# A change to a kernel

A Trainium2 kernel in raw Bass. Each change is traced through the code before it is run; then its result is given, and at the end why.

## The inputs

From the reference program:

~~~python
D_MODEL = 1024
BATCH = 1
SEQ = 128
DEPTH = 2
DEC_BATCH = 1
DEC_SEQ = 512
PAST_LEN = 128
GRID_W = 64
N_BRANCH = 4
BRANCH_W = 256
CONV_W = 3
GQA_HEADS = 4
GQA_KV_HEADS = 2
GQA_GROUP = GQA_HEADS // GQA_KV_HEADS
GQA_HEAD_DIM = 64
RET_HEADS = 4
RET_KEY_DIM = 64
RET_VAL_DIM = 64
RET_CHUNK = 128
DIFF_HEADS = 4
DIFF_HEAD_DIM = 32
Q_BLOCK = 128
ROPE_THETA = 10000.0
EPS = 1e-6
GQA_Q_W = GQA_HEADS * GQA_HEAD_DIM
GQA_KV_W = GQA_KV_HEADS * GQA_HEAD_DIM
RET_QK_W = RET_HEADS * RET_KEY_DIM
RET_V_W = RET_HEADS * RET_VAL_DIM
DIFF_QK_W = DIFF_HEADS * 2 * DIFF_HEAD_DIM
DIFF_V_W = DIFF_HEADS * 2 * DIFF_HEAD_DIM
IN_WIDTHS = (
    BRANCH_W, BRANCH_W, BRANCH_W, BRANCH_W,
    GQA_Q_W, GQA_KV_W, GQA_KV_W, BRANCH_W,
    RET_QK_W, RET_QK_W, RET_V_W, BRANCH_W,
    DIFF_QK_W, DIFF_QK_W, DIFF_V_W, BRANCH_W,
)
IN_W = sum(IN_WIDTHS)
kernel_name = "hybrid_prefix_diffusion_step"
~~~

The reference program's inputs, by name, type and shape:

~~~text
x_prompt: float32 [1, 128, 1024]
x_sample: float32 [1, 512, 1024]
cache_gqa_k: float32 [1, 2, 128, 2, 64]
cache_gqa_v: float32 [1, 2, 128, 2, 64]
cache_diff_k: float32 [1, 2, 128, 4, 2, 32]
cache_diff_v: float32 [1, 2, 128, 4, 64]
state_ret: float32 [1, 2, 2, 4, 64, 64]
c: float32 [1, 1024]
c_ctx: float32 [1024]
w_ada: float32 [2, 1024, 3072]
b_ada: float32 [2, 3072]
norm_gain: float32 [2, 1024]
w_in: float32 [2, 1024, 3840]
conv_w: float32 [2, 3, 256]
gqa_q_gain: float32 [2, 64]
gqa_k_gain: float32 [2, 64]
ret_decay: float32 [2, 2, 4]
diff_lambda: float32 [2, 4, 32]
diff_norm_gain: float32 [2, 64]
w_branch: float32 [2, 4, 256, 1024]
w_mgate: float32 [2, 1024, 4096]
w_out: float32 [2, 1024, 1024]
final_gain: float32 [1024]
~~~

## The kernel

This version passes the check below. Parts that the changes do not touch are left out, as marked.

~~~python
import math
from contextlib import ExitStack
import concourse.bass as bass
import concourse.mybir as mybir
from concourse.alu_op_type import AluOpType as ALU
ACT = mybir.ActivationFunctionType
AX = mybir.AxisListType
F32 = mybir.dt.float32
F32R = mybir.dt.float32r
P = 128
DM = 1024
KT = DM // P
DEPTH = 2
NT = 5
TOK = NT * P
HALF = TOK // 2
GRID_W = 64
RAW = 2
EARLY = 4
CW = 256
WK = KT + 2
EPS = 1e-6
KEYS = 5 * P
CTX_KEYS = 5
O_SCALE = 2.0 ** -30
LAMBDA_INIT = [0.8 - 0.6 * math.exp(-0.3 * l) for l in range(DEPTH)]
A_BG, A_CG, A_IN, A_GATE = 0, 256, 512, 768
B_Q, B_KV, B_GATE = 1024, 1280, 1536
C_Q, C_K, C_V, C_GATE = 1792, 2048, 2304, 2560
D_Q, D_K, D_V, D_GATE = 2816, 3072, 3328, 3584
R_GAIN, R_BADA, R_CONV, R_CTX, R_C, R_END = 0, 16, 64, 76, 84, 92
C_ID, C_ONE, C_RF, C_GF, C_RB, C_GB, C_POS, C_HALF, C_END = 0, 128, 256, 384, 512, 640, 768, 772, 780
ROPE_B, ROPE_D = 4 * 2 * 64, 4 * 2 * 32
class Step:
    def __init__(self, kind, l=0, br="", t=0, h=0, n=0, kt=0, what="", part=0, comps=(), src="", col=0, branch=None,
                 c=0, blk=0, half=0, j=0, pi=0, dest="", b=0, k=0, q=0, of=None):
        self.of = of
        self.kind, self.l, self.br, self.t, self.h, self.n, self.kt = kind, l, br, t, h, n, kt
        self.what, self.part, self.comps, self.src, self.col, self.branch = what, part, comps, src, col, branch
        self.c, self.blk, self.half, self.j, self.pi, self.dest, self.b, self.k, self.q = c, blk, half, j, pi, dest, b, k, q
def spread(main, side):
    out, at = [], 0
    for i, m in enumerate(main):
        out += m
        upto = (i + 1) * len(side) // len(main)
        for s in side[at:upto]:
            out += s
        at = upto
    return out
def staged(rows):
    n = max(g for g, _, _ in rows) + 1
    out = [[] for _ in range(n)]
    for g, _, steps in sorted(rows, key=lambda r: (r[0], r[1])):
        out[g] += steps
    return out
def key_groups(l, br):
    rows = []
    for i, kt in enumerate([0, CTX_KEYS, 1, 2, 3, 4]):
        rows.append((i, 5, [Step("cat", l=l, br=br, what="k", kt=kt)]))
        rows.append((i + 1, 0, [Step("turn", l=l, br=br, what="k", kt=kt)]))
    return staged(rows)
# ... lines 62 to 110 left out
def make_plan():
    plan = []
    n_chunk = [0]
    def chunk(l, src, col, branch=None):
        c = Step("load", l=l, n=n_chunk[0], src=src, col=col, branch=branch)
        n_chunk[0] += 1
        return c
    def pieces(c):
        return [Step("split", l=c.l, n=c.n, part=i, of=c) for i in range(4 if c.branch is None else 5)]
    early = [Step("asplit", l=0, c=c, q=1) for c in range(8)]
    later = [(0, c) for c in range(8, 12)] + [(1, c) for c in range(12)]
    for l in range(DEPTH):
        phases = []
        def tok(src, col, dest):
            c = chunk(l, src, col)
            return c, [[Step("ztok", l=l, n=c.n, t=t, dest=dest)] for t in range(NT)]
        def feat(col, dest):
            c = chunk(l, "w_in", col)
            return c, [[Step("zfeat", l=l, n=c.n, blk=b, half=h, dest=dest)] for b in range(2) for h in range(2)]
        def gates(i, pi, q):
            c = chunk(l, "w_mgate", i * DM + q * CW, branch=i)
            return c, [[Step("gate", l=l, n=c.n, blk=b, half=h),
                        Step("branch", l=l, n=c.n, blk=b, half=h, j=2 * q + b, pi=pi)]
                       for b in range(2) for h in range(2)]
        p1 = [tok("w_in", D_K, "dk"), tok("w_in", D_Q, "dq")]
# ... lines 136 to 147 left out
        def units(ch):
            out = []
            for c, us in ch:
                for k, u in enumerate(us):
                    out += [[("chunk", c, 2, 1)] * (k == 0) + [Step("pass", l=l, n=c.n, q=0, of=u[0])], [Step("pass", l=l, n=c.n, q=1, of=u[0])], u]
            return out
        def pair(two):
            (ck, _), (cq, _) = two
            k, q = units(two[:1]), units(two[1:])
            k[0][0], q[0] = ("chunk", ck, 1, 1), q[0][1:]
            q[9] = [("chunk", cq, 1, 1)] + q[9]
            kt, qt = ([sum(x[3 * t:3 * t + 3], []) for t in range(NT)] for x in (k, q))
            out = [kt[0]]
            for t in range(NT - 1):
                out += [kt[t + 1], qt[t]]
            return out + [qt[NT - 1]]
        body = []
        u = units(p1)
        flat = lambda groups: [s for g in groups for s in g]
        if l == 0:
            for c in range(8):
                body += [early[c]] + [Step("hstat", l=l, t=c - 1)] * (1 <= c < 6) + [Step("xscale", l=l, t=c - 2)] * (2 <= c < 7)
                body += ([Step("adat", l=0, c=c - 1)] if c else []) + [Step("ada", l=0, c=c, of=early[c])]
            body += [Step("adat", l=0, c=7), Step("scales", l=l), p1[0][0], *pieces(p1[0][0]), Step("hturn", l=l, t=0), Step("hturn", l=l, t=1)]
        pr = pair(p1[:2])
        for i, unit in enumerate(pr):
            body += unit
            if i % 2 == 0 and 2 + i // 2 < NT and (l == 0 or 2 + i // 2 >= 3):
                t = 2 + i // 2
                body += [Step("xscale", l=l, t=t + 1)] * (l > 0 and t + 1 < NT) + [Step("hturn", l=l, t=t)]
        body += [Step("decays")] * (l == 0)
        u = units(pa)
        for t in range(1, NT):
            u[2 * t - 1] = u[2 * t - 1] + [Step("vec", l=l, br="D", t=t, part=1)]
        if l == 0:
            for i in range(4 * DEPTH):
                u[8 + 2 * i] = u[8 + 2 * i] + [Step("mask", l=i // 4, h=i % 4)]
# ... lines 185 to 255 left out
    return number(out)
def number(plan):
    n = dict.fromkeys(("big", "big_act", "out", "bk", "tg", "tp", "hturn", "to", "sc", "maps", "exps", "rscore",
                       "adat", "pieces", "raw", "pow", "es", "head", "comb", "cat", "hstat", "ysplit", "msplit", "mod",
                       "qturn", "kdecay", "qdecay", "ada", "asplit", "vec", "bkd"), 0)
    raw_total = [0] * EARLY
    chunk_used = {}
    pieces_of, es_turn, head_to, qslot_sc, last_big = {}, {}, {}, {}, {}
    raws, comb_of, v_tiles = {}, {}, {}
    for s in plan:
        k = s.kind
        s.before = dict(n)
        if k in ("load", "asplit"):
            s.raw = n["raw"]
            s.slot = s.raw % (EARLY if k == "asplit" and s.q == 1 else RAW)
            s.last = raws.get(s.slot)
            raws[s.slot] = s
            raw_total[s.slot] += 32 if k == "load" and s.branch is not None else 16
            s.raw_target = raw_total[s.slot]
            n["raw"] += 1
            if k == "asplit":
                s.a = n["asplit"]
                n["asplit"] += 1
        if k == "split":
            s.rows = (2 * s.part, 2 * s.part + 2)
            s.used = chunk_used.get(s.n - 2)
            n["pieces"] += 1
            s.of.last_piece = s.piece = n["pieces"]
            pieces_of[s.n] = n["pieces"]
        if k == "ada":
            s.a = n["ada"]
            n["ada"] += 1
            assert s.of.a == s.a
        if k in ("ztok", "zfeat", "gate", "out"):
            s.big = n["big"]
            s.bank = s.big % 2
            s.pieces = pieces_of[s.n]
            s.bank_free = last_big.get(s.bank)
            n["big"] += 1
            chunk_used[s.n] = (n["big"], chunk_used.get(s.n, (0, 0))[1])
            if k == "out":
                n["out"] += 1
                last_big[s.bank] = ("out", n["out"])
            else:
# ... lines 300 to 396 left out
        if s.kind in ("oturn", "rout"):
# ... lines 398 to 408 left out
        if s.kind in ("hstat", "ystat"):
# ... lines 410 to 413 left out
def build(nc, t_in, t_out, x_mid, gate_rows):
    plan = make_plan()
    ctx = ExitStack()
    with ctx:
        def sb(name, shape, dt=F32):
            return ctx.enter_context(nc.sbuf_tensor(name, shape, dt))
        def bank(name, cols=512):
            return ctx.enter_context(nc.psum_tensor(name, [P, cols], F32))
        def sem(name):
            return ctx.enter_context(nc.semaphore(name))
        h_hi = sb("h_hi", [P, KT, TOK], F32R)
        h_lo = sb("h_lo", [P, KT, TOK], F32R)
        w_raw = sb("w_raw", [P, RAW, WK, CW])
        w_hi = sb("w_hi", [P, 2, WK, CW], F32R)
        w_lo = sb("w_lo", [P, 2, WK, CW], F32R)
        merged = sb("merged", [P, KT, TOK])
        za = sb("za", [P, NT, 512])
        zv = sb("zv", [P, NT + 1, 256])
        k_stack = sb("k_stack", [P, 8, 6 * P], F32R)
        q_stack = sb("q_stack", [P, 2, 4, P], F32R)
        work = sb("work", [P, 4 * TOK + 2 * TOK + 1024])
        y_hi = sb("y_hi", [P, 2, TOK], F32R)
        y_lo = sb("y_lo", [P, 2, TOK], F32R)
        gy = sb("gy", [P, 2, TOK])
        tg = sb("tg", [P, 2, HALF])
        ra = sb("ra", [P, 512])
        rb = sb("rb", [P, 512])
# ... lines 441 to 445 left out
        rope_b = sb("rope_b", [P, 4, 2, 64])
        rope_d = sb("rope_d", [P, 4, 2, 32])
        cols = sb("cols", [P, R_END])
        cond_w = sb("cond_w", [P, 2 * KT + 32])
        mod = sb("mod", [P, DEPTH, 24, 2])
        gs = sb("gs", [P, KT, 2])
        qk_gain = sb("qk_gain", [P, DEPTH, 2, 64])
        d_gain = sb("d_gain", [P, DEPTH, 64])
        neg_lam = sb("neg_lam", [P, DEPTH])
        lg = sb("lg", [P, DEPTH, 2, 4])
# ... lines 456 to 468 left out
        ident, ones = cst[:, 0:P], cst[:, P:2 * P]
        E, PT, CAT = 0, 4 * TOK, 6 * TOK
        catb = work[:, CAT:CAT + 1024]
        x_res = [za[:, 0:2, :].rearrange("p a b -> p (a b)"), za[:, 2:4, :].rearrange("p a b -> p (a b)"),
                 zv[:, 0:4, :].rearrange("p a b -> p (a b)"), work[:, E:E + 1024],
                 work[:, E + 1024:E + 2048]]
        gate_bc = work[:, PT:PT + 2048].rearrange("p (c n) -> p c n", c=2)
        final_gain = merged[:, 0:2, :].rearrange("p a b -> p (a b)")[:, 0:DM]
        mflat = merged[:, :, :].rearrange("p a b -> p (a b)")
        x_scaled = lambda l, t: mflat[:, (t % 2) * DM:(t % 2 + 1) * DM] if l else x_res[t]
        def raw_slot(i):
            return w_raw[:, i, 0:KT, :] if i < RAW else mflat[:, KT * CW * (i - RAW):KT * CW * (i - RAW + 1)].rearrange("p (k n) -> p k n", k=KT)
        def raw_rows(s):
            a, b = s.rows
            return raw_slot(s.of.slot)[:, a:b, :] if b <= KT else w_raw[:, s.of.slot, a:b, :]
        hf = [mflat[:, 2 * DM:3 * DM], mflat[:, 3 * DM:4 * DM]]
        squares = mflat[:, 4 * DM:5 * DM]
        cond = cond_w[:, 0:2 * KT].rearrange("p (k c) -> p k c", c=2)
# ... lines 487 to 489 left out
        shape_c = work[:, PT:PT + C_HALF - C_RF]
# ... lines 491 to 498 left out
        G = [bank("G0"), bank("G1")]
        BK = bank("BK")
        S = bank("S", 1024)
        TP = bank("TP", 1024)
        TO = bank("TO")
# ... lines 504 to 506 left out
        ada_used = sem("ada_used")
        mask_exp, mask_done = sem("mask_exp"), sem("mask_done")
        params_in, consts_in, cache_in = sem("params_in"), sem("consts_in"), sem("cache_in")
        x_in, xr_in = [sem(f"x_in{t}") for t in range(NT)], sem("xr_in")
        state_in, gain_in = sem("state_in"), sem("gain_in")
        hi_done, lo_done = sem("hi_done"), sem("lo_done")
        big_done, big_evac, out_evac = sem("big_done"), sem("big_evac"), sem("out_evac")
        bk_done, bk_evac, tg_used = sem("bk_done"), sem("bk_evac"), sem("tg_used")
        tp_done, tp_evac, h_half = sem("tp_done"), sem("tp_evac"), sem("h_half")
        to_done, to_evac = sem("to_done"), sem("to_evac")
        sc_done, max_ready, exp_done, sm_done, comb_done = sem("sc_done"), sem("max_ready"), sem("exp_done"), sem("sm_done"), sem("comb_done")
        cat_hi, cat_lo = sem("cat_hi"), sem("cat_lo")
        pow_ask, pow_done = sem("pow_ask"), sem("pow_done")
        sq_done, xs_done = sem("sq_done"), sem("xs_done")
        hh_done, hl_done = sem("hh_done"), sem("hl_done")
        y_ready, yh_done, yl_done = sem("y_ready"), sem("yh_done"), sem("yl_done")
        mh_done, ml_done = sem("mh_done"), sem("ml_done")
        onorm_done = sem("onorm_done")
        kdec_done, qdec_done, scan_done = sem("kdec_done"), sem("qdec_done"), sem("scan_done")
        gate_out, gate_in = sem("gate_out"), sem("gate_in")
        x_added, x_new, stored, cache_out = sem("x_added"), sem("x_new"), [sem(f"stored{t}") for t in range(NT)], sem("cache_out")
        y_stored = sem("y_stored")
        dve_step, act_step = sem("dve_step"), sem("act_step")
        setup_act, setup_dve, setup_pe, mod_done = sem("setup_act"), sem("setup_dve"), sem("setup_pe"), sem("mod_done")
        vec_done = sem("vec_done")
        x_tile = lambda l, t: (x_mid[t * P:(t + 1) * P, :] if l else
                               t_in["x_prompt"][0] if t == 0 else t_in["x_sample"][0, (t - 1) * P:t * P, :])
# ... lines 534 to 545 left out
        def raw_chunk(s):
            w = t_in["w_ada" if s.kind == "asplit" else s.src][s.l]
            col = s.c * CW if s.kind == "asplit" else s.col
            return w[:, col:col + CW].rearrange("(k p) c -> p k c", p=P)
        block = ctx.enter_context(nc.Block())
        @block.sync
        def _(sp):
            sp.dma_start(table[R_CTX:R_C, :], t_in["c_ctx"].rearrange("(r c) -> r c", c=P)).then_inc(tables_in, 16)
            sp.dma_start(table[R_C:R_END, :], t_in["c"].rearrange("b (r c) -> (b r) c", c=P)).then_inc(tables_in, 16)
            sp.dma_start(cst[:, :], t_in["consts"][:, 0:256]).then_inc(tables_in, 16)
            sp.dma_start(table[R_GAIN:R_BADA, :], t_in["norm_gain"].rearrange("l (r c) -> (l r) c", c=P)).then_inc(tables_in, 16)
            sp.dma_start(table[R_BADA:R_CONV, :], t_in["b_ada"].rearrange("l (r c) -> (l r) c", c=P)).then_inc(tables_in, 16)
            sp.dma_start(table[R_CONV:R_CTX, :], t_in["conv_w"].rearrange("l k (r c) -> (l k r) c", c=P)).then_inc(tables_in, 16)
            sp.dma_start(small[:, :], t_in["consts"][:, C_HALF:C_END]).then_inc(small_in, 16)
            for s in plan:
                if s.kind in ("load", "asplit"):
                    if s.last and s.last.kind == "load":
                        sp.wait_ge(lo_done, s.last.last_piece)
                    elif s.last:
                        sp.wait_ge(ada_used, s.last.a + 1)
                    sp.dma_start(raw_slot(s.slot), raw_chunk(s)).then_inc(raw_in[s.slot], 16)
                    if s.kind == "load" and s.branch is not None:
                        q = (s.col % DM)
                        sp.dma_start(w_raw[:, s.slot, KT:WK, :],
                                     t_in["w_branch"][s.l, s.branch][:, q:q + CW].rearrange("(k p) c -> p k c", p=P)
                                     ).then_inc(raw_in[s.slot], 16)
                if s.kind == "ynorm":
                    sp.wait_ge(x_new, 2 * s.t + s.part + 1)
                    half = slice(512 * s.part, 512 * s.part + 512)
                    sp.dma_start(y_tile(s.t)[:, half], x_res[s.t][:, half]).then_inc(y_stored, 16)
            sp.wait_ge(y_stored, 32 * NT)
        @block.gpsimd
        def _(pool):
            for t in range(2):
                pool.dma_start(x_res[t], x_tile(0, t)).then_inc(x_in[t], 16)
            for t in range(2, NT):
                pool.dma_start(x_res[t], x_tile(0, t)).then_inc(x_in[t], 16)
            pool.wait_ge(small_in, 16)
            for s in plan:
                if s.kind == "hstat":
                    if s.t == 0:
                        if s.l > 0:
                            pool.wait_ge(to_done, s.before["to"])
                        pool.dma_start(kc[:, :], t_in["cache_diff_k"][0, s.l].rearrange("t h c d -> t (h c d)")).then_inc(cache_in, 16)
                        pool.dma_start(zv[:, NT, :], t_in["cache_diff_v"][0, s.l].rearrange("t h d -> t (h d)")).then_inc(cache_in, 16)
                if s.kind == "ztok" and s.t == 0:
                    if s.dest in ("dk", "dv"):
# ... lines 593 to 597 left out
                    if s.dest == "bkv":
                        pool.wait_ge(to_done, s.before["to"])
                        pool.wait_ge(cat_lo, s.before["cat"])
                        pool.dma_start(kc[:, 0:P], t_in["cache_gqa_k"][0, s.l].rearrange("t h d -> t (h d)")).then_inc(cache_in, 16)
                        pool.dma_start(zv[:, NT, 0:P], t_in["cache_gqa_v"][0, s.l].rearrange("t h d -> t (h d)")).then_inc(cache_in, 16)
                        pool.wait_ge(big_evac, s.before["big_act"] + 1)
                        pool.dma_start(t_out["gqa_v"][0, s.l].rearrange("t h d -> t (h d)"), zv[:, 0, 0:P]).then_inc(cache_out, 16)
                    if s.dest == "ck":
                        pool.wait_ge(tp_done, s.before["tp"])
                        for d, (c, p0) in enumerate([(0, 0), (3, 64)]):
                            pool.dma_start(states[p0:p0 + 64, c, :, :], t_in["state_ret"][0, s.l, d].rearrange("h k v -> k h v")).then_inc(state_in, 16)
                if s.kind == "vec" and s.br == "B":
                    if s.part == 0:
# ... lines 611 to 669 left out
        def cat_source(s):
            if s.what == "k":
                return kc[:, :] if s.kt == 0 else za[:, 0 if s.kt == CTX_KEYS else s.kt, 256:512]
            return za[:, s.t, 128 * s.part:128 * s.part + 128] if s.br == "D" else za[:, s.t, 0:256]
        def cat_tile(s):
            return s.t if s.what == "q" else 0 if s.kt == CTX_KEYS else s.kt
        def e_slot(i):
            return work[:, E + (i % 4) * TOK:E + (i % 4 + 1) * TOK]
        def p_slot(i):
            return work[:, PT + (i % 2) * TOK:PT + (i % 2 + 1) * TOK]
        def y_source(br):
            return merged[:, 2:4, :] if br == "A" else gy[:, :, :]
        A_SLOT = {"bg": 0, "cg": 2, "in": 4, "agate": 6}
        @block.scalar
        def _(act):
            steps = [0]
            def after(ins):
                steps[0] += 1
                ins.then_inc(act_step, 1)
                act.wait_ge(act_step, steps[0])
            act.wait_ge(cols_ready, 1)
            nc.scalar.activation(tanh_c, cols[:, R_CTX:R_END], ACT.Tanh, scale=0.5).then_inc(tanh_done, 1)
            act.dma_start(shape_c, t_in["consts"][:, C_RF:C_HALF]).then_inc(consts_in, 16)
            act.dma_start(lg[:, :, :, :].rearrange("p l a h -> p (l a h)"),
                          t_in["ret_decay"].rearrange("l a h -> (l a h)").partition_broadcast(P)).then_inc(params_in, 16)
            act.dma_start(rb[:, 0:256], t_in["diff_lambda"].rearrange("l a d -> (l a d)").partition_broadcast(P)).then_inc(params_in, 16)
            act.dma_start(qk_gain[:, :, 0, :], t_in["gqa_q_gain"].partition_broadcast(P)).then_inc(params_in, 16)
            act.dma_start(qk_gain[:, :, 1, :], t_in["gqa_k_gain"].partition_broadcast(P)).then_inc(params_in, 16)
            act.dma_start(d_gain[:, :, :], t_in["diff_norm_gain"].partition_broadcast(P)).then_inc(params_in, 16)
            act.dma_start(rope_b[:, :, :, :], t_in["rope_b"].rearrange("p (t a n) -> p t a n", t=4, a=2)).then_inc(consts_in, 16)
            act.dma_start(rope_d[:, :, :, :], t_in["rope_d"].rearrange("p (t a n) -> p t a n", t=4, a=2)).then_inc(consts_in, 16)
            for s in plan:
                k = s.kind
                if k == "decays":
                    act.wait_ge(setup_dve, 1)
                    after(nc.scalar.activation(ra[:, 0:16], ra[:, 0:16], ACT.Exp, scale=-1.0))
                    nc.scalar.activation(ra[:, 16:32], ra[:, 0:16], ACT.Ln, bias=1.0).then_inc(setup_act, 1)
                    nc.scalar.activation(e_sum[:, 0:4], msq[:, 0:4], ACT.Exp).then_inc(setup_act, 1)
                elif k == "mask":
# ... lines 709 to 717 left out
                    for d in range(2):
                        nc.scalar.activation(decay[:, P * (2 * (i % 2) + d):P * (2 * (i % 2) + d + 1)],
                                             rel[:, 2 * d, :], ACT.Exp, scale=lg[:, s.l, d, s.h:s.h + 1]).then_inc(mask_exp, 1)
                if k == "split":
                    act.wait_ge(raw_in[s.of.slot], s.of.raw_target)
                    if s.n >= 2:
                        for done, count in zip((big_done, bk_done), s.used):
                            if count:
                                act.wait_ge(done, count)
                    a, b = s.rows
                    nc.scalar.activation(w_hi[:, s.n % 2, a:b, :], raw_rows(s), ACT.Copy).then_inc(hi_done, 1)
                elif k == "hstat":
                    if s.l == 0:
                        act.wait_ge(x_in[s.t], 16)
                        if s.t:
                            act.wait_ge(sq_done, s.t)
                        nc.scalar.activation(squares, x_res[s.t], ACT.Square, accum_out=ssum[:, s.t:s.t + 1]).then_inc(sq_done, 1)
                elif k == "out":
                    act.wait_ge(x_added, s.before["out"] + 1)
                    act.wait_ge(ml_done, NT * (s.l + 1))
                    act.wait_ge(sq_done, NT + s.before["out"])
                    nc.scalar.activation(squares[:, 0:CW], x_res[s.t][:, s.q * CW:(s.q + 1) * CW], ACT.Square,
                                         accum_out=qsum[:, s.t, s.q:s.q + 1]).then_inc(sq_done, 1)
                elif k == "hturn":
                    act.wait_ge(mod_done, s.l + 1)
                    act.wait_ge(tp_done, s.tp + 1)
                    done = s.l * NT + s.t
                    if done >= 2:
                        act.wait_ge(hl_done, done - 1)
                    if s.l > 0:
                        act.wait_ge(ml_done, NT * s.l)
                    c = 0 if s.t == 0 else 1
                    for kt in range(4):
                        ins = nc.scalar.activation(hf[s.t % 2][:, kt * P:(kt + 1) * P], TP[:, kt * P:(kt + 1) * P], ACT.Identity,
                                                   scale=gs[:, kt, c:c + 1], bias=mod[:, s.l, kt, c:c + 1])
                    ins.then_inc(tp_evac, 1)
                    act.wait_ge(tp_evac, s.tp + 1)
                    act.wait_ge(h_half, done + 1)
                    if s.big0:
                        act.wait_ge(big_done, s.big0)
                    nc.scalar.activation(h_hi[:, :, s.t * P:(s.t + 1) * P], hf[s.t % 2].rearrange("p (k n) -> p k n", k=KT),
                                         ACT.Copy).then_inc(hh_done, 1)
                elif k in ("ztok", "zfeat", "gate"):
                    g = G[s.bank]
# ... lines 762 to 857 left out
        def _(dve):
            steps = [0]
            def after(*ins):
                for i in ins:
                    i.then_inc(dve_step, 1)
                steps[0] += len(ins)
                dve.wait_ge(dve_step, steps[0])
            V = nc.vector
            def ask_rstd(s, src, m, width, scratch, eps=EPS):
                after(V.tensor_tensor(scratch, src, src, ALU.mult))
                dve.wait_ge(pow_done, s.pow - 1)
                after(V.tensor_reduce(msq[:, 0:m], scratch, AX.X, ALU.add))
                V.tensor_scalar(st[:, 0:m], msq[:, 0:m], 1.0 / width, eps, ALU.mult, ALU.add).then_inc(pow_ask, 1)
# ... lines 871 to 881 left out
            for s in plan:
                k = s.kind
                if k == "decays":
# ... lines 885 to 895 left out
                    for l in range(DEPTH):
                        after(V.tensor_scalar(neg_lam[:, l:l + 1], e_sum[:, 2 * l + 1:2 * l + 2], LAMBDA_INIT[l], None, ALU.subtract))
                        after(V.tensor_tensor(neg_lam[:, l:l + 1], neg_lam[:, l:l + 1], e_sum[:, 2 * l:2 * l + 1], ALU.subtract))
                    V.tensor_tensor(lgf, lgf, ra[:, 16:32], ALU.subtract).then_inc(setup_dve, 1)
                    dve.wait_ge(setup_dve, 2)
                elif k == "mask":
# ... lines 902 to 904 left out
                    after(V.tensor_tensor(f, f, rel[:, 1, :], ALU.mult), V.tensor_tensor(b, b, rel[:, 3, :], ALU.mult))
                    V.tensor_tensor(mask[:, s.l, s.h, :], f, b, ALU.add).then_inc(mask_done, 1)
                if k == "split":
                    a, b = s.rows
                    dve.wait_ge(hi_done, s.piece)
                    V.tensor_tensor(w_lo[:, s.n % 2, a:b, :], raw_rows(s), w_hi[:, s.n % 2, a:b, :].bitcast(F32), ALU.subtract).then_inc(lo_done, 1)
                if k == "ada":
                    dve.wait_ge(ada_used, s.a + 1)
                    dve.wait_ge(to_done, s.before["to"])
                    V.tensor_copy(ada_rows[:, :], BK[:, 0:CW]).then_inc(bk_evac, 1)
                elif k == "adat":
                    dve.wait_ge(to_done, s.to + 1)
                    b0 = R_BADA + 24 * s.l + 2 * s.c
                    m = mod[:, s.l, 2 * s.c:2 * s.c + 2, :]
                    after(V.tensor_reduce(m, TO[:, 0:2 * P].rearrange("p (b j r) -> p b r j", b=2, j=4)[:, :, 0:2, :], AX.X, ALU.add))
                    V.tensor_tensor(m, m, cols[:, b0:b0 + 2].unsqueeze(2).broadcast_to([P, 2, 2]), ALU.add).then_inc(to_evac, 1)
                elif k == "scales":
                    dve.wait_ge(to_evac, s.before["to"])
                    if s.l == 0:
                        dve.wait_ge(ada_used, s.before["ada"])
                    if s.l > 0:
                        dve.wait_ge(hh_done, NT * s.l)
                    V.scalar_tensor_tensor(out=gs[:, :, :], in0=mod[:, s.l, KT:2 * KT, :], scalar=1.0,
                                           in1=cols[:, R_GAIN + KT * s.l:R_GAIN + KT * (s.l + 1)].unsqueeze(2).broadcast_to([P, KT, 2]),
                                           op0=ALU.add, op1=ALU.mult).then_inc(mod_done, 1)
                elif k == "hstat":
                    dve.wait_ge(pow_done, s.pow - 1)
                    if s.l == 0:
                        dve.wait_ge(sq_done, s.t + 1)
                    else:
                        dve.wait_ge(sq_done, 4 * NT * s.l + s.t + 1)
                        after(V.tensor_reduce(ssum[:, s.t:s.t + 1], qsum[:, s.t, :], AX.X, ALU.add))
                    V.tensor_scalar(st[:, s.t:s.t + 1], ssum[:, s.t:s.t + 1], 1.0 / DM, EPS, ALU.mult, ALU.add).then_inc(pow_ask, 1)
                elif k == "xscale":
                    dve.wait_ge(pow_done, s.pow)
                    if s.l > 0 and s.xs_free:
                        dve.wait_ge(tp_done, s.xs_free)
                    if s.l > 0:
                        dve.wait_ge(ml_done, NT * s.l)
                        dve.wait_ge(mh_done, NT * s.l)
                    V.tensor_scalar(x_scaled(s.l, s.t), x_res[s.t], rs[:, s.t:s.t + 1], None, ALU.mult).then_inc(xs_done, 1)
                elif k == "hturn":
                    dve.wait_ge(tp_done, s.tp + 1)
                    dve.wait_ge(mod_done, s.l + 1)
                    done = s.l * NT + s.t
                    if done >= 2:
                        dve.wait_ge(hh_done, done - 1)
                        dve.wait_ge(hl_done, done - 1)
                    c = 0 if s.t == 0 else 1
                    for kt in range(4, KT):
                        ins = V.tensor_scalar(hf[s.t % 2][:, kt * P:(kt + 1) * P], TP[:, kt * P:(kt + 1) * P], gs[:, kt, c:c + 1],
                                              mod[:, s.l, kt, c:c + 1], ALU.mult, ALU.add)
                    ins.then_inc(h_half, 1)
                    dve.wait_ge(hh_done, done + 1)
                    V.tensor_tensor(h_lo[:, :, s.t * P:(s.t + 1) * P], hf[s.t % 2].rearrange("p (k n) -> p k n", k=KT),
                                    h_hi[:, :, s.t * P:(s.t + 1) * P].bitcast(F32), ALU.subtract).then_inc(hl_done, 1)
                elif k == "zfeat" and s.dest in ("gate", "agate"):
                    half = slice(s.half * HALF, (s.half + 1) * HALF)
# ... lines 963 to 1157 left out
                elif k == "ystat":
                    dve.wait_ge(pow_done, s.pow - 1)
                    dve.wait_ge(sq_done, 4 * NT * DEPTH + s.t + 1)
                    after(V.tensor_reduce(ssum[:, s.t:s.t + 1], qsum[:, s.t, :], AX.X, ALU.add))
                    V.tensor_scalar(st[:, s.t:s.t + 1], ssum[:, s.t:s.t + 1], 1.0 / DM, EPS, ALU.mult, ALU.add).then_inc(pow_ask, 1)
                elif k == "ynorm":
                    dve.wait_ge(pow_done, s.pow)
# ... lines 1165 to 1169 left out
        def _(pe):
            mm = nc.tensor.matmul
            def tp_free(s):
                if s.tp:
                    pe.wait_ge(tp_evac, s.tp)
                if s.tp_h:
                    pe.wait_ge(h_half, s.tp_h)
            pe.wait_ge(tables_in, 16 * 6)
            nc.tensor.transpose(TP[:, 0:R_END], table[0:R_END, :], ident[0:R_END, 0:R_END]).then_inc(setup_pe, 1)
            pe.wait_ge(cond_ready, 1)
            for s in plan:
                k = s.kind
                if k in ("pass", "ztok", "zfeat", "gate", "out"):
                    i = s.q if k == "pass" else 2
                    if k == "pass":
                        s = s.of
                        k = "main"
                    if i == 0 and s.bank_free:
                        pe.wait_ge(big_evac if s.bank_free[0] == "act" else out_evac, s.bank_free[1])
                    if s.kind == "ztok" and s.dest in ("dk", "dq"):
                        pe.wait_ge(hl_done, NT * s.l + s.t + 1)
                    elif s.kind == "out":
                        pe.wait_ge(ml_done, NT * s.l + s.t + 1)
                    else:
                        pe.wait_ge(hl_done, NT * (s.l + 1))
                    w = s.n % 2
                    pe.wait_ge(hi_done, s.pieces)
                    token = s.kind in ("ztok", "out")
                    g = G[s.bank]
                    if token:
                        t = slice(s.t * P, (s.t + 1) * P)
                        order = [(h_hi, w_hi), (h_lo, w_hi), (h_hi, w_lo)]
                    else:
                        half = slice(s.half * HALF, (s.half + 1) * HALF)
                        c = slice(s.blk * P, (s.blk + 1) * P)
                        order = [(w_hi, h_hi), (w_hi, h_lo), (w_lo, h_hi)]
                    a, b = order[i]
                    if i == 2:
                        pe.wait_ge(lo_done, s.pieces)
                    for kt in range(KT):
                        first, last = i == 0 and kt == 0, i == 2 and kt == KT - 1
                        if token:
                            ins = mm(g[:, 0:CW], a[:, kt, t], b[:, w, kt, :], start=first, stop=last)
                        else:
                            ins = mm(g[:, 0:HALF], a[:, w, kt, c], b[:, kt, half], start=first, stop=last)
                    if i == 2:
                        ins.then_inc(big_done, 1)
                if k == "branch":
# ... lines 1218 to 1229 left out
                if k == "ada":
                    if s.bk_evac:
                        pe.wait_ge(bk_evac, s.bk_evac)
                    if s.bk_tg:
                        pe.wait_ge(tg_used, s.bk_tg)
                    pe.wait_ge(raw_in[s.of.slot], s.of.raw_target)
                    raw = raw_slot(s.of.slot)
                    for kt in range(KT):
                        r = 32 * (kt % 4)
                        ins = mm(BK[r:r + 32, 0:CW], cond_w[:, 2 * kt:2 * kt + 32], raw[:, kt, :], start=kt < 4, stop=kt >= 4, tile_position=(0, r))
                    ins.then_inc(ada_used, 1)
                elif k == "adat":
                    if s.to:
# ... lines 1243 to 1245 left out
                        ins = nc.tensor.transpose(TO[:, b * P:(b + 1) * P], ada_rows[:, b * P:(b + 1) * P], ident)
                    ins.then_inc(to_done, 1)
                elif k == "hturn":
                    tp_free(s)
                    pe.wait_ge(xs_done, s.l * NT + s.t + 1)
                    for kt in range(KT):
                        ins = nc.tensor.transpose(TP[:, kt * P:(kt + 1) * P], x_scaled(s.l, s.t)[:, kt * P:(kt + 1) * P], ident)
                    ins.then_inc(tp_done, 1)
                elif k == "turn":
                    tp_free(s)
                    pe.wait_ge(cat_lo, s.cat)
                    for i in range(8 if (s.what, s.br) == ("k", "D") else 4):
                        ins = nc.tensor.transpose(TP[:, i * P:(i + 1) * P], catb[:, i * P:(i + 1) * P], ident)
                    ins.then_inc(tp_done, 1)
                elif k == "map":
                    if s.sc_exp:
                        pe.wait_ge(exp_done, s.sc_exp)
                    if s.sc_sm:
                        pe.wait_ge(sm_done, s.sc_sm)
                    pe.wait_ge(tp_evac, s.q_need)
                    for i, comp in enumerate(s.comps):
                        if s.t == 0:
# ... lines 1268 to 1343 left out
INS = ["x_prompt", "x_sample", "cache_gqa_k", "cache_gqa_v", "cache_diff_k", "cache_diff_v", "state_ret", "c", "c_ctx",
       "w_ada", "b_ada", "norm_gain", "w_in", "conv_w", "gqa_q_gain", "gqa_k_gain", "ret_decay", "diff_lambda",
       "diff_norm_gain", "w_branch", "w_mgate", "w_out", "final_gain"]
OUTS = [("y_prompt", (1, P, DM)), ("y_sample", (1, 4 * P, DM)), ("gqa_k", (1, DEPTH, P, 2, 64)), ("gqa_v", (1, DEPTH, P, 2, 64)),
# ... lines 1348 to 1368 left out
def kernel(**inputs):
# ... lines 1370 to 1375 left out
    t_in = {n: nc.dram_tensor("in_" + n, a.shape, F32, kind="ExternalInput").ap() for n, a in arrays.items()}
    t_out = {n: nc.dram_tensor("out_" + n, shape, F32, kind="ExternalOutput").ap() for n, shape in OUTS}
    x_mid = nc.dram_tensor("x_mid", (NT * P, DM), F32, kind="Internal").ap()
    gate_rows = nc.dram_tensor("gate_rows", (DEPTH, 2, DM), F32, kind="Internal").ap()
# ... lines 1380 to 1383 left out
~~~

## The check

Each version is built for the chip and then run in the instruction-level simulator with its race detector on. The run must end, and the outputs must be finite and agree with the reference within bounds. A version can fail by a data race, a semaphore race, a deadlock, NaN or inf, wrong values, a read of memory that it has not written, or a refusal by the build. The simulator fills memory that was never written with NaN and refuses most reads of bytes that still belong to an earlier tile. The race detector takes semaphore waits and drains, with what follows from them, as order. Queue order serves between TensorE's matmuls and transposes, except in the row-tile case below; on another engine it does not order a compute instruction's write after an earlier compute instruction's read, whatever the distance. It also counts as data races, when nothing orders them, two engines on one PSUM bank and 32-partition quadrant, reads included; two matmuls from different row tiles of one tiling mode into one bank and quadrant; and two Pool instructions in which different Q7 cores both read or both write the same 16 partitions, the cores being counted from each operand's start partition. A wait on an engine's compute instruction covers its earlier compute instructions. Most reads of SBUF or PSUM bytes last written under another tensor's name are refused, padding included.

## Change 1, to the kernel above

~~~diff
--- before.py
+++ after.py
@@ -117,7 +117,8 @@
         return c
     def pieces(c):
         return [Step("split", l=c.l, n=c.n, part=i, of=c) for i in range(4 if c.branch is None else 5)]
-    early = [Step("asplit", l=0, c=c, q=1) for c in range(8)]
+    order = [0, 4, 1, 5, 2, 6, 3, 7]
+    early = [Step("asplit", l=0, c=c, q=1) for c in order]
     later = [(0, c) for c in range(8, 12)] + [(1, c) for c in range(12)]
     for l in range(DEPTH):
         phases = []
@@ -165,16 +166,24 @@
         u = units(p1)
         flat = lambda groups: [s for g in groups for s in g]
         if l == 0:
-            for c in range(8):
-                body += [early[c]] + [Step("hstat", l=l, t=c - 1)] * (1 <= c < 6) + [Step("xscale", l=l, t=c - 2)] * (2 <= c < 7)
-                body += ([Step("adat", l=0, c=c - 1)] if c else []) + [Step("ada", l=0, c=c, of=early[c])]
-            body += [Step("adat", l=0, c=7), Step("scales", l=l), p1[0][0], *pieces(p1[0][0]), Step("hturn", l=l, t=0), Step("hturn", l=l, t=1)]
+            def quarter(j):
+                return [Step("adat", l=0, c=order[2 * j + 1]), Step("scales", l=0, part=j), Step("hquarter", l=0, part=j)]
+            for i, c in enumerate(order):
+                body += [early[i]] + [Step("hstat", l=0, t=i - 1)] * (i in (1, 2)) + [Step("xscale", l=0, t=i - 2)] * (i in (2, 3))
+                body += [Step("hturn", l=0, t=0)] * (i == 3)
+                if i % 2:
+                    body += [Step("adat", l=0, c=order[i - 1])]
+                elif i:
+                    body += quarter(i // 2 - 1)
+                body += [Step("ada", l=0, c=c, of=early[i])] + [Step("xfirst", l=0, t=i - 3)] * (i >= 5)
+            body += quarter(3) + [p1[0][0], *pieces(p1[0][0]), Step("hturn", l=0, t=1), Step("hstat", l=0, t=2), Step("xscale", l=0, t=2)]
         pr = pair(p1[:2])
         for i, unit in enumerate(pr):
             body += unit
             if i % 2 == 0 and 2 + i // 2 < NT and (l == 0 or 2 + i // 2 >= 3):
                 t = 2 + i // 2
                 body += [Step("xscale", l=l, t=t + 1)] * (l > 0 and t + 1 < NT) + [Step("hturn", l=l, t=t)]
+                body += [Step("hstat", l=l, t=t + 1), Step("xscale", l=l, t=t + 1)] * (l == 0 and t + 1 < NT)
         body += [Step("decays")] * (l == 0)
         u = units(pa)
         for t in range(1, NT):
@@ -259,7 +268,7 @@
                        "adat", "pieces", "raw", "pow", "es", "head", "comb", "cat", "hstat", "ysplit", "msplit", "mod",
                        "qturn", "kdecay", "qdecay", "ada", "asplit", "vec", "bkd"), 0)
     raw_total = [0] * EARLY
-    chunk_used = {}
+    chunk_used, first_piece = {}, {}
     pieces_of, es_turn, head_to, qslot_sc, last_big = {}, {}, {}, {}, {}
     raws, comb_of, v_tiles = {}, {}, {}
     for s in plan:
@@ -281,6 +290,8 @@
             s.used = chunk_used.get(s.n - 2)
             n["pieces"] += 1
             s.of.last_piece = s.piece = n["pieces"]
+            if s.part == 0:
+                first_piece[s.n] = n["pieces"] - 1
             pieces_of[s.n] = n["pieces"]
         if k == "ada":
             s.a = n["ada"]
@@ -290,6 +301,7 @@
             s.big = n["big"]
             s.bank = s.big % 2
             s.pieces = pieces_of[s.n]
+            s.piece0 = first_piece[s.n] if s.n not in chunk_used else None
             s.bank_free = last_big.get(s.bank)
             n["big"] += 1
             chunk_used[s.n] = (n["big"], chunk_used.get(s.n, (0, 0))[1])
@@ -429,7 +441,9 @@
         merged = sb("merged", [P, KT, TOK])
         za = sb("za", [P, NT, 512])
         zv = sb("zv", [P, NT + 1, 256])
+        k_at = nc.sbuf_base
         k_stack = sb("k_stack", [P, 8, 6 * P], F32R)
+        early_raw = nc.alloc_sbuf_tensor_at("early_raw", [P, EARLY - RAW, KT, CW], F32, offset=k_at)
         q_stack = sb("q_stack", [P, 2, 4, P], F32R)
         work = sb("work", [P, 4 * TOK + 2 * TOK + 1024])
         y_hi = sb("y_hi", [P, 2, TOK], F32R)
@@ -477,7 +491,7 @@
         mflat = merged[:, :, :].rearrange("p a b -> p (a b)")
         x_scaled = lambda l, t: mflat[:, (t % 2) * DM:(t % 2 + 1) * DM] if l else x_res[t]
         def raw_slot(i):
-            return w_raw[:, i, 0:KT, :] if i < RAW else mflat[:, KT * CW * (i - RAW):KT * CW * (i - RAW + 1)].rearrange("p (k n) -> p k n", k=KT)
+            return w_raw[:, i, 0:KT, :] if i < RAW else early_raw[:, i - RAW, :, :]
         def raw_rows(s):
             a, b = s.rows
             return raw_slot(s.of.slot)[:, a:b, :] if b <= KT else w_raw[:, s.of.slot, a:b, :]
@@ -519,6 +533,7 @@
         pow_ask, pow_done = sem("pow_ask"), sem("pow_done")
         sq_done, xs_done = sem("sq_done"), sem("xs_done")
         hh_done, hl_done = sem("hh_done"), sem("hl_done")
+        hq_act, hq_dve, hq_hi = sem("hq_act"), sem("hq_dve"), sem("hq_hi")
         y_ready, yh_done, yl_done = sem("y_ready"), sem("yh_done"), sem("yl_done")
         mh_done, ml_done = sem("mh_done"), sem("ml_done")
         onorm_done = sem("onorm_done")
@@ -569,6 +584,16 @@
                         sp.dma_start(w_raw[:, s.slot, KT:WK, :],
                                      t_in["w_branch"][s.l, s.branch][:, q:q + CW].rearrange("(k p) c -> p k c", p=P)
                                      ).then_inc(raw_in[s.slot], 16)
+                    if s.kind == "load" and s.n == 1:
+                        sp.dma_start(shape_c, t_in["consts"][:, C_RF:C_HALF]).then_inc(consts_in, 16)
+                        sp.dma_start(lg[:, :, :, :].rearrange("p l a h -> p (l a h)"),
+                                      t_in["ret_decay"].rearrange("l a h -> (l a h)").partition_broadcast(P)).then_inc(params_in, 16)
+                        sp.dma_start(rb[:, 0:256], t_in["diff_lambda"].rearrange("l a d -> (l a d)").partition_broadcast(P)).then_inc(params_in, 16)
+                        sp.dma_start(qk_gain[:, :, 0, :], t_in["gqa_q_gain"].partition_broadcast(P)).then_inc(params_in, 16)
+                        sp.dma_start(qk_gain[:, :, 1, :], t_in["gqa_k_gain"].partition_broadcast(P)).then_inc(params_in, 16)
+                        sp.dma_start(d_gain[:, :, :], t_in["diff_norm_gain"].partition_broadcast(P)).then_inc(params_in, 16)
+                        sp.dma_start(rope_b[:, :, :, :], t_in["rope_b"].rearrange("p (t a n) -> p t a n", t=4, a=2)).then_inc(consts_in, 16)
+                        sp.dma_start(rope_d[:, :, :, :], t_in["rope_d"].rearrange("p (t a n) -> p t a n", t=4, a=2)).then_inc(consts_in, 16)
                 if s.kind == "ynorm":
                     sp.wait_ge(x_new, 2 * s.t + s.part + 1)
                     half = slice(512 * s.part, 512 * s.part + 512)
@@ -578,12 +603,13 @@
         def _(pool):
             for t in range(2):
                 pool.dma_start(x_res[t], x_tile(0, t)).then_inc(x_in[t], 16)
-            for t in range(2, NT):
-                pool.dma_start(x_res[t], x_tile(0, t)).then_inc(x_in[t], 16)
             pool.wait_ge(small_in, 16)
             for s in plan:
+                if s.kind == "xfirst":
+                    pool.wait_ge(ada_used, s.before["ada"])
+                    pool.dma_start(x_res[s.t], x_tile(0, s.t)).then_inc(x_in[s.t], 16)
                 if s.kind == "hstat":
-                    if s.t == 0:
+                    if s.t == (0 if s.l else 2):
                         if s.l > 0:
                             pool.wait_ge(to_done, s.before["to"])
                         pool.dma_start(kc[:, :], t_in["cache_diff_k"][0, s.l].rearrange("t h c d -> t (h c d)")).then_inc(cache_in, 16)
@@ -689,15 +715,6 @@
                 act.wait_ge(act_step, steps[0])
             act.wait_ge(cols_ready, 1)
             nc.scalar.activation(tanh_c, cols[:, R_CTX:R_END], ACT.Tanh, scale=0.5).then_inc(tanh_done, 1)
-            act.dma_start(shape_c, t_in["consts"][:, C_RF:C_HALF]).then_inc(consts_in, 16)
-            act.dma_start(lg[:, :, :, :].rearrange("p l a h -> p (l a h)"),
-                          t_in["ret_decay"].rearrange("l a h -> (l a h)").partition_broadcast(P)).then_inc(params_in, 16)
-            act.dma_start(rb[:, 0:256], t_in["diff_lambda"].rearrange("l a d -> (l a d)").partition_broadcast(P)).then_inc(params_in, 16)
-            act.dma_start(qk_gain[:, :, 0, :], t_in["gqa_q_gain"].partition_broadcast(P)).then_inc(params_in, 16)
-            act.dma_start(qk_gain[:, :, 1, :], t_in["gqa_k_gain"].partition_broadcast(P)).then_inc(params_in, 16)
-            act.dma_start(d_gain[:, :, :], t_in["diff_norm_gain"].partition_broadcast(P)).then_inc(params_in, 16)
-            act.dma_start(rope_b[:, :, :, :], t_in["rope_b"].rearrange("p (t a n) -> p t a n", t=4, a=2)).then_inc(consts_in, 16)
-            act.dma_start(rope_d[:, :, :, :], t_in["rope_d"].rearrange("p (t a n) -> p t a n", t=4, a=2)).then_inc(consts_in, 16)
             for s in plan:
                 k = s.kind
                 if k == "decays":
@@ -738,8 +755,22 @@
                     act.wait_ge(sq_done, NT + s.before["out"])
                     nc.scalar.activation(squares[:, 0:CW], x_res[s.t][:, s.q * CW:(s.q + 1) * CW], ACT.Square,
                                          accum_out=qsum[:, s.t, s.q:s.q + 1]).then_inc(sq_done, 1)
-                elif k == "hturn":
-                    act.wait_ge(mod_done, s.l + 1)
+                elif k == "hquarter":
+                    j = s.part
+                    act.wait_ge(tp_done, 1)
+                    act.wait_ge(mod_done, j + 1)
+                    nc.scalar.activation(hf[0][:, 2 * j * P:(2 * j + 1) * P], TP[:, 2 * j * P:(2 * j + 1) * P], ACT.Identity,
+                                         scale=gs[:, 2 * j, 0:1], bias=mod[:, 0, 2 * j, 0:1]).then_inc(tp_evac if j == 3 else hq_act, 1)
+                    if j == 3:
+                        act.wait_ge(tp_evac, 1)
+                        act.wait_ge(h_half, 1)
+                    else:
+                        act.wait_ge(hq_act, j + 1)
+                        act.wait_ge(hq_dve, j + 1)
+                    nc.scalar.activation(h_hi[:, 2 * j:2 * j + 2, 0:P], hf[0][:, 2 * j * P:(2 * j + 2) * P].rearrange("p (k n) -> p k n", k=2),
+                                         ACT.Copy).then_inc(hh_done if j == 3 else hq_hi, 1)
+                elif k == "hturn" and (s.l, s.t) != (0, 0):
+                    act.wait_ge(mod_done, s.l + 4)
                     act.wait_ge(tp_done, s.tp + 1)
                     done = s.l * NT + s.t
                     if done >= 2:
@@ -920,12 +951,11 @@
                     V.tensor_tensor(m, m, cols[:, b0:b0 + 2].unsqueeze(2).broadcast_to([P, 2, 2]), ALU.add).then_inc(to_evac, 1)
                 elif k == "scales":
                     dve.wait_ge(to_evac, s.before["to"])
-                    if s.l == 0:
-                        dve.wait_ge(ada_used, s.before["ada"])
                     if s.l > 0:
                         dve.wait_ge(hh_done, NT * s.l)
-                    V.scalar_tensor_tensor(out=gs[:, :, :], in0=mod[:, s.l, KT:2 * KT, :], scalar=1.0,
-                                           in1=cols[:, R_GAIN + KT * s.l:R_GAIN + KT * (s.l + 1)].unsqueeze(2).broadcast_to([P, KT, 2]),
+                    a, b = (0, KT) if s.l else (2 * s.part, 2 * s.part + 2)
+                    V.scalar_tensor_tensor(out=gs[:, a:b, :], in0=mod[:, s.l, KT + a:KT + b, :], scalar=1.0,
+                                           in1=cols[:, R_GAIN + KT * s.l + a:R_GAIN + KT * s.l + b].unsqueeze(2).broadcast_to([P, b - a, 2]),
                                            op0=ALU.add, op1=ALU.mult).then_inc(mod_done, 1)
                 elif k == "hstat":
                     dve.wait_ge(pow_done, s.pow - 1)
@@ -943,9 +973,24 @@
                         dve.wait_ge(ml_done, NT * s.l)
                         dve.wait_ge(mh_done, NT * s.l)
                     V.tensor_scalar(x_scaled(s.l, s.t), x_res[s.t], rs[:, s.t:s.t + 1], None, ALU.mult).then_inc(xs_done, 1)
-                elif k == "hturn":
+                elif k == "hquarter":
+                    j = s.part
+                    if j == 0:
+                        dve.wait_ge(tp_done, 1)
+                    dve.wait_ge(mod_done, j + 1)
+                    V.tensor_scalar(hf[0][:, (2 * j + 1) * P:(2 * j + 2) * P], TP[:, (2 * j + 1) * P:(2 * j + 2) * P], gs[:, 2 * j + 1, 0:1],
+                                    mod[:, 0, 2 * j + 1, 0:1], ALU.mult, ALU.add).then_inc(h_half if j == 3 else hq_dve, 1)
+                    if j == 3:
+                        dve.wait_ge(hh_done, 1)
+                    else:
+                        dve.wait_ge(hq_hi, j + 1)
+                    ins = V.tensor_tensor(h_lo[:, 2 * j:2 * j + 2, 0:P], hf[0][:, 2 * j * P:(2 * j + 2) * P].rearrange("p (k n) -> p k n", k=2),
+                                          h_hi[:, 2 * j:2 * j + 2, 0:P].bitcast(F32), ALU.subtract)
+                    ins.then_inc(hl_done if j == 3 else dve_step, 1)
+                    steps[0] += j < 3
+                elif k == "hturn" and (s.l, s.t) != (0, 0):
                     dve.wait_ge(tp_done, s.tp + 1)
-                    dve.wait_ge(mod_done, s.l + 1)
+                    dve.wait_ge(mod_done, s.l + 4)
                     done = s.l * NT + s.t
                     if done >= 2:
                         dve.wait_ge(hh_done, done - 1)
@@ -1187,13 +1232,13 @@
                     if i == 0 and s.bank_free:
                         pe.wait_ge(big_evac if s.bank_free[0] == "act" else out_evac, s.bank_free[1])
                     if s.kind == "ztok" and s.dest in ("dk", "dq"):
-                        pe.wait_ge(hl_done, NT * s.l + s.t + 1)
+                        pe.wait_ge(hl_done if i else hh_done, NT * s.l + s.t + 1)
                     elif s.kind == "out":
-                        pe.wait_ge(ml_done, NT * s.l + s.t + 1)
+                        pe.wait_ge(ml_done if i else mh_done, NT * s.l + s.t + 1)
                     else:
                         pe.wait_ge(hl_done, NT * (s.l + 1))
+                    pe.wait_ge(hi_done, s.pieces if s.piece0 is None or i else s.piece0 + 1)
                     w = s.n % 2
-                    pe.wait_ge(hi_done, s.pieces)
                     token = s.kind in ("ztok", "out")
                     g = G[s.bank]
                     if token:
@@ -1205,9 +1250,11 @@
                         order = [(w_hi, h_hi), (w_hi, h_lo), (w_lo, h_hi)]
                     a, b = order[i]
                     if i == 2:
-                        pe.wait_ge(lo_done, s.pieces)
+                        pe.wait_ge(lo_done, s.pieces if s.piece0 is None else s.piece0 + 1)
                     for kt in range(KT):
                         first, last = i == 0 and kt == 0, i == 2 and kt == KT - 1
+                        if s.piece0 is not None and kt in (2, 4, 6) and i != 1:
+                            pe.wait_ge(lo_done if i else hi_done, s.piece0 + kt // 2 + 1)
                         if token:
                             ins = mm(g[:, 0:CW], a[:, kt, t], b[:, w, kt, :], start=first, stop=last)
                         else:
~~~

### Trace

**Step 1. Inventory.**
- `order = [0,4,1,5,2,6,3,7]`: order of the eight early `asplit` steps.
- Layer-0 prologue: adds `quarter(j)` (adat, scales part j, hquarter part j), `xfirst`, `hturn` t=0 at i==3, and later `hstat`/`xscale` for t=2..4.
- `number`: adds `first_piece` and `s.piece0`.
- SBUF: `early_raw` is placed at the base of `k_stack`, and `raw_slot` for i≥2 uses it in place of `mflat`.
- Semaphores: `hq_act`, `hq_dve`, `hq_hi`.
- SP: eight constant and parameter DMAs move here from ACT, after load n==1.
- Pool: x tiles 2..4 load at `xfirst`; layer 0's `kc` and `zv[:, NT]` DMAs move to hstat t==2.
- ACT and DVE: new `hquarter` branches; the hturn wait becomes `mod_done ≥ s.l + 4`; `scales` works by part and drops its `ada_used` wait.
- PE: pass 0 waits on `hh_done`/`mh_done`, with per-piece `hi_done`/`lo_done` waits.

**Step 2. Chunk order and adat.** At i=0 only ada(0) runs. At i=1, adat(order[0]=0) precedes ada(4). At i=2, quarter(0) runs adat(order[1]=4) before ada(1). At i=7, adat(order[6]=3) precedes ada(7), and the tail quarter(3) runs adat(7). Each ada is followed by its own adat before the next one. The ids are `a`=0..7, and `of=early[i]` has the same index, so `assert s.of.a == s.a` holds.

Does scales part j have its inputs? It reads mod rows 8+2j and 9+2j, which chunk 4+j writes (2c = 8+2j). The bias rows 2j and 2j+1 come from chunk j. Both are in place, and `dve.wait_ge(to_evac, s.before["to"])` covers them.

**Step 3. mod_done counts.** Layer 0 increments four times and layer 1 once, giving 5. Hturn waits 4 for l=0 and 5 for l=1. Hquarter j waits j+1. These agree. Any further `mod_done` wait would be in lines left out.

**Step 4. early_raw.** Its size is 2·8·256·4 = 16384 B per partition, inside `k_stack`'s 8·768·4 = 24576 B. Slots 2 and 3 serve raw 2, 3, 6 and 7. The second trip waits `ada_used ≥ s.last.a + 1`, that is 3 and 4.

Can a `k_stack` write meet the last ada read? Each key turn is a PE transpose issued after all eight early adas, and its evacuation waits on that turn's `tp_done`. A wait on an engine's compute instruction covers its earlier compute instructions. DMA writes are covered because PE waits `raw_in` before each ada. Whether `k_stack` is filled anywhere at startup is not shown.

**Step 5. mflat without the raw slots.** Was the dropped `ada_used` wait needed? It kept `hf` (mflat 2048..4095) clear of raw slots 2 and 3. Those slots are now in `early_raw`, and `squares` starts at 4096. The removal is sound.

**Step 6. Pool and x tiles.** `xfirst` runs at i=5, 6 and 7 for t=2, 3 and 4, with before["ada"] = 6, 7 and 8, all reachable. `x_res[2]` is `zv` rows 0..3, and the cache DMA writes row 5. ACT still waits `x_in[s.t]`. hstat(2), xscale(2) come after hturn(1); hturn(2) follows in `pr`. Next hstat(3), xscale(3), and so on to t=4. `pow_done` guards `st`, and each xscale directly follows its hstat. No cycle appears.

**Step 7. SP DMAs.** Load n==1 uses a slot last held by an early asplit or a load, and waits for progress that does not depend on `decays`. For slot 1 the last early holder is a=5, so `ada_used ≥ 6`. The completion totals of `consts_in` and `params_in` are unchanged. Their consumers' waits are partly left out, so nothing more can be said about them.

**Step 8. The first transpose into TP.** `bank("TP", 1024)` is 4096 B per partition, two banks. Blocks kt 0..3 (columns 0..511) lie in the first bank and kt 4..7 in the second. hturn(0,0) on PE writes all eight and increments `tp_done` to 1. The older hturn evacuation keeps the engines apart: ACT has `for kt in range(4)` and DVE has `for kt in range(4, KT)`.

**Step 9. hquarter, j=0.** ACT:
`act.wait_ge(tp_done, 1)`, `act.wait_ge(mod_done, 1)`, then it reads `TP[:, 2 * j * P:(2 * j + 1) * P]`, columns 0..127.
DVE:
`dve.wait_ge(tp_done, 1)`, `dve.wait_ge(mod_done, 1)`, then it reads `TP[:, (2 * j + 1) * P:(2 * j + 2) * P]`, columns 128..255.
Both reads cover 128 partitions of the first TP bank.

Does anything order the two reads? ACT waits `hq_dve ≥ 1` only after its own TP read, before the `h_hi` copy. DVE waits `hq_hi ≥ 1` only after its own TP read. No `hq_act` wait stands on DVE, and `mod_done` 1 releases both at once. The Trainium skill's PSUM page says that two engines on one bank and quadrant collide even when both read and their columns are disjoint. The suspicion stands.

**Step 10. Middle and last quarters.** For j=1, ACT reads columns 256..383 and DVE 384..511, again both in the first bank. For j=2 they read 512..639 and 640..767, both in the second bank. For j=3 they read 768..895 and 896..1023, with `tp_evac` and `h_half` as increments; again neither read waits for the other. The conflict occurs in all four quarters.

Across quarters, DVE's j+1 read follows its `hq_hi ≥ j+1` wait, which orders it after ACT's read j. That does nothing for the pair within a quarter.

**Step 11. Rest of hquarter.** ACT's h_hi copy waits for both halves of `hf[0]`, and DVE's h_lo subtraction waits for `hq_hi` or `hh_done`. `steps[0] += j < 3` keeps `dve_step` in count. The operands are fp32 PSUM reads with SBUF [P,1] scalars, which is legal. No deadlock: ACT and DVE exchange in the same order.

**Step 12. PE pieces.** For a first unit with piece0=p, pass 0 waits `hi_done` p+1, then p+2, p+3 and p+4 at kt=2, 4 and 6. Pass 1 waits for all pieces. Pass 2 follows the same ladder on `lo_done`. For plain chunks of four pieces this is complete. `hh_done` covers `h_hi` on pass 0, and pass 1 waits `hl_done` before `h_lo`.

A gate chunk has five pieces, and `lo_done` now reaches only p+4 before `branch`, which would need rows 8..9 of `w_lo`. Whether `branch` waits itself lies in the left-out lines; this stays open and would come later.

**Step 13. Weighing.** The first expected fault is at hquarter 0: ScalarE and VectorE read one TP bank and the same quadrants with no ordering between them. It is independent of data and present on every schedule, since no wait relates the two reads. The possible branch/`w_lo` gap ranks behind it and would be of the same class. The builder's acceptance of `alloc_sbuf_tensor_at` is a small remaining risk. The forecast is a data race by PSUM bank conflict.

Verdict before the run: it fails with a data race (chance of passing: 4 in 100).

### Result

The version failed with a data race.

~~~text
PsumBankConflict: PSUM bank conflict (core 0): DVE READ(TP) and the earlier Activation READ(TP) both use PSUM bank 5, partitions 0-31, and nothing orders them: the earlier instruction is Activation instruction #4 and engine DVE is only synchronized with Activation instructions through #3.
Prior Instruction I-524 : ACT Activation wait:S[mod_done]>=1 out=[dt.float32@merged_set+2048:[[5120, 128], [1, 128]]] in=[dt.float32@TP_set:[[1024, 128], [1, 128]], dt.float32@mod_set:[[96, 128], [1, 1]], dt.float32@gs_set:[[16, 128], [1, 1]], 0] func=ActivationFunctionType.Identity  update:S[hq_act]++1
Current Instruction I-3757 : DVE TensorScalarPtr wait:S[mod_done]>=1 out=[dt.float32@merged_set+2176:[[5120, 128], [1, 128]]] in=[dt.float32@TP_set+128:[[1024, 128], [1, 128]], dt.float32@gs_set+2:[[16, 128], [1, 1]], dt.float32@mod_set+2:[[96, 128], [1, 1]]] op0=AluOpType.mult reverse0=False op1=AluOpType.add reverse1=False apply_transpose=False is_tensor_scalar_addr=False is_scalar_tensor_tensor=False is_tensor_tensor_scan=False negate_second_output=False  update:S[hq_dve]++1
~~~

## Trying a fix

Steps 9 and 10 found this fault: I-524 is ACT's and I-3757 DVE's `hquarter` read, quarter 0, both in bank 5. A repair can order each pair; DVE can wait on `hq_act` or `tp_evac`, as ACT already waits for DVE before its next quarter.

~~~diff
--- before.py
+++ after.py
@@ -979,4 +979,5 @@
                         dve.wait_ge(tp_done, 1)
                     dve.wait_ge(mod_done, j + 1)
+                    dve.wait_ge(tp_evac if j == 3 else hq_act, 1 if j == 3 else j + 1)
                     V.tensor_scalar(hf[0][:, (2 * j + 1) * P:(2 * j + 2) * P], TP[:, (2 * j + 1) * P:(2 * j + 2) * P], gs[:, 2 * j + 1, 0:1],
                                     mod[:, 0, 2 * j + 1, 0:1], ALU.mult, ALU.add).then_inc(h_half if j == 3 else hq_dve, 1)
~~~

DVE's TP read now follows ACT's in all four quarters, and ACT's next read follows its `hq_dve` wait. ACT's read needs only `tp_done` and the `mod_done` that DVE has already raised, so no cycle forms. Later increments follow the counted ones on ACT. The gap of step 12 remains the main risk: `lo_done` stops at four of five pieces before `branch`, whose own waits are not printed. `early_raw` is a smaller risk. Chance of passing: 60 in 100.

The patched version passed the check.

The run confirms that one wait on DVE orders the `TP` reads of all four quarters, and the check passes; the patched version was not run on a chip. The patch cures the fault and gives up only the overlap of the two reads within a quarter. ACT's `hq_dve` and `h_half` waits, moved ahead of its read, would be the mirror place. No race showed at `branch` either, whose waits remain unprinted.

## Why change 1 failed

The rule is that ScalarE and VectorE may not be in one PSUM bank and 32-partition quadrant without order, even when both read and their columns are disjoint. It comes from the check and the Trainium skill's PSUM page. Before the change, hturn gave ScalarE kt 0 to 3 and VectorE kt 4 to 7, one bank each.

A chip would be harmed when the reads overlap, which the shared release makes likely (not run): the PSUM page measured status 1004 and wrong data for read against read with disjoint columns.

The trace in hindsight. The forecast before the first run was right, by the real cause. Step 9 decided it, with the bank width from step 8, and step 10 holds for the other quarters.

Step 5 is false in "clear of raw slots 2 and 3": old slot 2 was mflat 0 to 2047, disjoint from `hf` at 2048 to 4095; only slot 3 overlapped. Its conclusion about the dropped wait stands. Step 6's "each xscale directly follows its hstat" holds for t=2 to 4 only: xscale(0) comes after hstat(1), and xscale(1) comes one trip of the loop after hstat(1). This has no part in the fault.

The second doubt, step 12's `lo_done` reach of p+4 before `branch`, led to no failure: the patched version leaves those waits as they were and passed. What orders `branch` behind the fifth piece is in left-out lines, so the print does not show it. The doubt about `alloc_sbuf_tensor_at` is settled: the version was built and simulated. Steps 4 and 7 left parts open on unprinted lines.

To carry over. When a PSUM evacuation shared by ScalarE and VectorE is re-split into interleaved blocks, compute the bank and 32-partition quadrants of each engine's read in the same trip, and look for a wait that orders one read after the other, since disjoint columns of one bank and quadrant still conflict.
